# A change to a kernel

A Trainium2 kernel in Tile. Each change is traced through the code before it is run; then its result is given, and at the end why.

## The inputs

From the reference program:

~~~python
D_MODEL = 1024
BATCH = 1
SEQ = 512
DEPTH = 2
GRID_W = 64
CTX_LEN = 256
N_MOD = 6
FFN_HIDDEN = -(-8 * D_MODEL // (3 * 256)) * 256
NORM_EPS = 1e-6
FOURIER_WIDTH = D_MODEL // 2
FOURIER_GROUPS = 4
FOURIER_GROUP_DIM = FOURIER_WIDTH // FOURIER_GROUPS
SSD_HEAD_DIM = 64
SSD_INNER = 3 * D_MODEL // 2
SSD_HEADS = SSD_INNER // SSD_HEAD_DIM
SSD_GROUPS = 4
SSD_HEADS_PER_GROUP = SSD_HEADS // SSD_GROUPS
SSD_STATE = 128
SSD_CONV = 5
SSD_CHUNK = 128
SSD_XBC = SSD_INNER + 2 * SSD_GROUPS * SSD_STATE
DT_MIN = 0.001
DT_MAX = 0.1
EVEN_IN = FOURIER_WIDTH + SSD_INNER + SSD_XBC + 2 * SSD_HEADS
EVEN_SPLIT = [FOURIER_WIDTH, FOURIER_WIDTH + SSD_INNER, FOURIER_WIDTH + SSD_INNER + SSD_XBC]
EVEN_OUT = FOURIER_WIDTH + SSD_INNER
ATTN_HEADS = D_MODEL // 128
ATTN_QK_DIM = 64
ATTN_V_DIM = 2 * ATTN_QK_DIM
QK_WIDTH = ATTN_HEADS * 2 * ATTN_QK_DIM
ATTN_WIDTH = ATTN_HEADS * ATTN_V_DIM
ATTN_SCALE = ATTN_QK_DIM ** -0.5
Q_BLOCK = 128
ROPE_BASE = 10000.0
~~~

The reference program's inputs, by name, type and shape:

~~~text
x: float32 [1, 512, 1024]
c: float32 [1, 1024]
ctx: float32 [1, 256, 1024]
c_ctx: float32 [1024]
mod_w: float32 [2, 1024, 6144]
mod_b: float32 [2, 6144]
norm_g: float32 [2, 4, 1024]
ffn_w_gate: float32 [2, 1024, 2816]
ffn_w_up: float32 [2, 1024, 2816]
ffn_w_down: float32 [2, 2816, 1024]
ev_w_in: float32 [1, 1024, 4656]
ev_conv_w: float32 [1, 5, 2560]
ev_conv_b: float32 [1, 2560]
ev_dt_bias: float32 [1, 2, 24]
ev_a_log: float32 [1, 2, 24]
ev_d_skip: float32 [1, 2, 24]
ev_gnorm_g: float32 [1, 1536]
ev_w_out: float32 [1, 2048, 1024]
od_w_in: float32 [1, 1024, 4096]
od_lambda: float32 [1, 4, 64]
od_subln_g: float32 [1, 128]
od_conv_w: float32 [1, 31, 512]
od_conv_b: float32 [1, 512]
od_cnorm_g: float32 [1, 512]
od_cnorm_b: float32 [1, 512]
od_w_out: float32 [1, 1536, 1024]
~~~

## The kernel

This version passes the check below. Parts that the changes do not touch are left out, as marked.

~~~python
import math
from contextlib import ExitStack
import concourse.bass as bass
import concourse.tile as tile
from concourse import mybir
from concourse._compat import with_exitstack
F32 = mybir.dt.float32
F32R = mybir.dt.float32r
I32 = mybir.dt.int32
AF = mybir.ActivationFunctionType
ALU = mybir.AluOpType
AX = mybir.AxisListType
PSUM = bass.MemoryType.PSUM
DRAM = bass.MemoryType.DRAM
SUB, ADD, MUL = ALU.subtract, ALU.add, ALU.mult
SEQ = 512
CTX = 256
T = SEQ + CTX
KT = 8
NH = 22
EPS = 1e-6
GW = 384
CW = 772
FILL_LEAD = 1.0
SG_M, SG_N = 768, 896
LAMBDA_INIT = 0.8 - 0.6 * math.exp(-0.3)
SCALE = 64 ** -0.5
V_C = 0
V_MODB = 16
V_NORMG = V_MODB + 96
V_CW5 = V_NORMG + 64
V_CB5 = V_CW5 + 100
V_GN = V_CB5 + 20
V_CW31 = V_GN + 12
V_CB31 = V_CW31 + 124
V_CNG = V_CB31 + 4
V_CNB = V_CNG + 4
V_SUB = V_CNB + 4
V_N = V_SUB + 1
C_N = 128 * 5 + 4
UI_F = 0
UI_XBC = 4
UI_Z = 24
UI_DT = 36
UO_Q = 0
UO_K = 8
UO_V = 16
UO_U = 24
@with_exitstack
def backbone_kernel(ctx, tc, xt, vec, dtrow, dskip, lam, w_mod, w_gate, w_up, w_down, w_in0, w_out0, w_in1, w_out1,
                    consts, dft_c, dft_l, rope, segbg, w_conv, out):
    nc = tc.nc
    def pool(es, name, bufs=1, space=None, side=None):
        kw = {}
        if space is not None:
            kw["space"] = space
        if space is not DRAM:
            kw["reuse_waits"] = "tile"
        if side is not None:
            kw["side"] = side
        return es.enter_context(tc.tile_pool(name=name, bufs=bufs, **kw))
    dram = pool(ctx, "dram", 1, DRAM)
    cst = pool(ctx, "cst")
    big = pool(ctx, "big")
    vecs = cst.tile([128, V_N], F32, name="vecs")
    nc.sync.dma_start(out=vecs, in_=vec)
    cs = cst.tile([128, C_N], F32, name="cs")
    nc.scalar.dma_start(out=cs, in_=consts)
    ident = cs[:, 0:128]
    mask2 = cs[:, 128:384].rearrange("p (a b) -> p a b", a=2)
    upper = cs[:, 128:256]
    lower = cs[:, 256:384]
    ones = cs[:, 384:512]
    sel = cs[:, 512:640]
    qmask = cs[:, 640:644]
    eps = cst.tile([128, 1], F32, name="eps")
    nc.vector.memset(eps, EPS)
    newt = cst
    def vcol(off, n=1):
        return vecs[:, off:off + n]
    def f32(ap):
        return ap.bitcast(F32)
    def split(raw, hi, lo, eng=None):
        nc.scalar.copy(hi, raw)
        (eng or nc.vector).tensor_tensor(out=lo, in0=raw, in1=f32(hi), op=SUB)
    class Weights:
        def __init__(self, es, raw, n, pool_every=0, haste=0):
            self.haste = haste
            self.p = pool(es, "wp", side="right")
            self.raw_bufs, self.n, self.every, self.count = raw, n, pool_every, 0
        def raw(self, src, n=1024):
            r = self.p.tile([128, 1024], F32, tag="raw", name="raw", bufs=self.raw_bufs)
            self.last = nc.sync.dma_start(out=r[:, 0:n], in_=src).ins
            return r
        def unit(self, src):
            r = self.r = self.raw(src)
            w = self.p.tile([128, 2, 1024], F32R, tag="w", name="w", bufs=self.n)
            hi, lo = w[:, 0], w[:, 1]
            self.count += 1
            with tc.high_priority(offset=self.haste):
                split(r, hi, lo, nc.gpsimd if self.every and self.count % self.every == 0 else None)
            return hi, lo
    def mm3(parts, lhs, rhs, start, stop):
        (lh, ll), (rh, rl) = lhs, rhs
        for i, (a, b) in enumerate(((lh, rh), (lh, rl), (ll, rh))):
            for dst, sl in parts:
                last = nc.tensor.matmul(dst, a, b[:, sl], start=(start and i == 0), stop=(stop and i == 2))
        return last.ins
    LAT, CTXS, ALL = slice(0, SEQ), slice(SEQ, T), slice(0, T)
    BLK = [slice(0, 256), slice(256, 512), slice(512, 768)]
    def parts(ps, nt=T):
        r = [(ps[:, LAT], LAT)]
        if nt == T:
            r.append((ps[:, CTXS], CTXS))
        return r
    def proj(dst, unit, xh, xl):
        hi, lo = unit
        hi = hi.rearrange("p (k m) -> p k m", k=KT)
        lo = lo.rearrange("p (k m) -> p k m", k=KT)
        for k in range(KT):
            mm3(dst, (hi[:, k, :], lo[:, k, :]), (xh[:, k, :], xl[:, k, :]), k == 0, k == KT - 1)
    def proj_blocks(ps, unit, xh, xl, nt):
        for b in BLK[:nt // 256]:
            proj([(ps[:, b], b)], unit, xh, xl)
    mod = cst.tile([128, 2, 2, 6, KT], F32, name="mod")
    silw = cst.tile([128, 2 * KT + 30], F32, name="silw")
    nc.vector.memset(silw[:, 2 * KT:], 0.0)
    silc = silw[:, 0:2 * KT].rearrange("p (k w) -> p k w", w=2)
    gate_g = cst.tile([128, 2, 2, 2, KT], F32, name="gate_g")
    in_g = cst.tile([128, 2, 2, 2, KT], F32, name="in_g")
    nc.scalar.activation(silc, vcol(V_C, 16).rearrange("p (k w) -> p k w", w=2), AF.Silu)
    def mod_done(l, w, j):
        if j in (1, 4):
            n = 0 if j == 1 else 2
            nc.vector.scalar_tensor_tensor(out=in_g[:, l, w, j // 3, :], in0=mod[:, l, w, j, :], scalar=1.0,
                                           in1=vcol(V_NORMG + l * 32 + n * 8, 8), op0=ADD, op1=MUL)
        if j in (2, 5):
            n = 1 if j == 2 else 3
            nc.vector.tensor_tensor(out=gate_g[:, l, w, j // 3, :], in0=mod[:, l, w, j, :],
                                    in1=vcol(V_NORMG + l * 32 + n * 8, 8), op=MUL)
    def mod_vec(modp, psum1, l, j, nb):
        ps = psum1()
        for k in range(KT):
            raw = modp.tile([128, 1024], F32, tag="mraw", name="mraw", bufs=nb)
            nc.sync.dma_start(out=raw, in_=w_mod[l, j, k])
            mod_quarters(ps, silw[:, 2 * k:2 * k + 32], raw, k == 0, k == KT - 1)
            yield
        mrow = modp.tile([128, 256], F32, tag="mraw", name="mrow", bufs=nb)
        yield from mod_rows(mrow, ps, l, j, 2)
    def mod_vec1(load, acc, row, psum1, j):
        for k in range(KT):
            raw = load(w_mod[1, j, k])
            c = silc[:, k, 0:1]
            if k == 0:
                nc.vector.tensor_scalar(out=acc, in0=raw, scalar1=c, scalar2=None, op0=MUL)
            else:
                nc.vector.scalar_tensor_tensor(out=acc, in0=raw, scalar=c, in1=acc, op0=MUL, op1=ADD)
            if k < KT - 1:
                yield
        ps = psum1()
        mod_quarters(ps, ones[:, 0:32], acc, True, True)
        drain(mod_rows(row(), ps, 1, j, 1))
        yield
    def mod_quarters(ps, still, raw, start, stop):
        for q in range(4):
            nc.tensor.matmul(ps[32 * q:32 * q + 32, 0:256], still, raw[:, q * 256:q * 256 + 256], start=start,
                             stop=stop)
    def mod_rows(mrow, ps, l, j, n):
        nc.scalar.copy(mrow, ps[:, 0:256])
        yield
        for h in range(2):
            nc.tensor.transpose(ps[:, 256 + h * 128:384 + h * 128], mrow[:, h * 128:h * 128 + 128], ident)
        mt = ps[:, 256:512].rearrange("p (h q c) -> p q h c", h=2, q=4)
        for w in range(n):
            nc.vector.tensor_tensor(out=mod[:, l, w, j, :].rearrange("p (q h) -> p q h", h=2), in0=mt[:, :, :, w],
                                    in1=vcol(V_MODB + l * 48 + j * 8, 8).rearrange("p (q h) -> p q h", h=2), op=ADD)
            mod_done(l, w, j)
        yield
    def chain(*gens):
        for g in gens:
            yield from g
    def step(gen, n=1):
        for _ in range(n):
            if next(gen, "end") == "end":
                return
    def step_after(gen, n, after):
        with ExitStack() as st:
            for i in after:
                st.enter_context(tc.issue_after(i))
            step(gen, n)
    def drain(gen):
        for _ in gen:
            pass
    def bk(r, n):
        return r.unsqueeze(1).to_broadcast([128, n, 256])
    nrm = {2: 1, 3: 2048}
    def rsqrt(y, src, count):
        n = src.shape[-1]
        vt = newt.tile([128, 2, 4], F32, tag="vt", name="vt", bufs=3)
        v, t = vt[:, 0, 0:n], vt[:, 1, 0:n]
        yi = y.bitcast(I32)
        nc.vector.tensor_scalar(out=v, in0=src, scalar1=1.0 / count, scalar2=EPS, op0=MUL, op1=ADD)
        nc.vector.tensor_scalar(out=yi, in0=v.bitcast(I32), scalar1=-0.5, scalar2=0x5f1ffff9, op0=MUL, op1=ADD)
        for a, b in ((-0.703952253, 1.68191439), (-0.50000016, 1.50000048)):
            nc.vector.scalar_tensor_tensor(out=t, in0=v, scalar=a, in1=y, op0=MUL, op1=MUL)
            nc.vector.tensor_tensor(out=t, in0=t, in1=y, op=MUL)
            nc.vector.scalar_tensor_tensor(out=y, in0=t, scalar=b, in1=y, op0=ADD, op1=MUL)
    def rstd(psum1, sq, count):
        for r in rstd_stages(psum1, sq, count):
            pass
        return r
    fence = [None]
    nqp = [None]
# ... lines 214 to 237 stand in the diff
        r = nrm[0].tile([128, nrm[1]], F32, tag="nr", name="nr", bufs=512 // nrm[1])[:, 0:n]
        nc.scalar.copy(r, ps2[:, 0:n])
        yield r
    def squares(src, sq=None):
        if sq is None:
            sq = nrm[0].tile([128, nrm[3]], F32, tag="sq", name="sq", bufs=nrm[2])
            sq = sq[:, 0:2048].rearrange("p (k t) -> p k t", k=KT)
        for a in range(0, KT, 2):
            nc.scalar.activation(sq[:, a:a + 2], src[:, a:a + 2], AF.Square)
        return sq
    def sums(src):
        sq = nrm[0].tile([128, 2048], F32, tag="sq", name="sq", bufs=1).rearrange("p (k t) -> p k t", k=KT)
        for a in range(0, KT, 2):
            nc.scalar.activation(sq[:, a:a + 2], src[:, a:a + 2], AF.Square)
            if a:
                nc.vector.tensor_tensor(out=sq[:, 0:2], in0=sq[:, 0:2], in1=sq[:, a:a + 2], op=ADD)
        return sq
    def scale_rows(t, src, r):
        for e, a, b in ((nc.vector, 0, 5), (nc.gpsimd, 5, KT)):
            e.tensor_tensor(out=t[:, a:b], in0=src[:, a:b], in1=bk(r, b - a), op=MUL)
    KG = 4
    turned = []
    def affine1(t, l, w, half):
        g, m = in_g[:, l, w, half], mod[:, l, w, 3 * half]
        for k in range(4):
            nc.vector.tensor_scalar(out=t[:, k], in0=t[:, k], scalar1=g[:, k:k + 1], scalar2=m[:, k:k + 1],
                                    op0=MUL, op1=ADD)
        for k in range(4, KT):
            nc.scalar.activation(t[:, k], t[:, k], AF.Identity, scale=g[:, k:k + 1], bias=m[:, k:k + 1])
    def affine2(t, xh, xl):
        act = nc.scalar.copy(xh[:, 0:4], t[:, 0:4])
        nc.vector.tensor_tensor(out=xl[:, 0:4], in0=t[:, 0:4], in1=f32(xh[:, 0:4]), op=SUB)
        nc.vector.tensor_copy(xh[:, 4:8], t[:, 4:8])
        dve = nc.vector.tensor_tensor(out=xl[:, 4:6], in0=t[:, 4:6], in1=f32(xh[:, 4:6]), op=SUB)
        pool_ = nc.gpsimd.tensor_tensor(out=xl[:, 6:8], in0=t[:, 6:8], in1=f32(xh[:, 6:8]), op=SUB)
        turned[:] = [dve.ins, act.ins, pool_.ins]
    def affine(t, l, w, half, xh, xl):
        affine1(t, l, w, half)
        affine2(t, xh, xl)
    def gate(t, src, g):
        for k in range(KG, KT):
            nc.scalar.activation(t[:, k], src[:, k], AF.Copy, scale=g[:, k:k + 1])
    def scale_both(t, src, g, r, half):
        if half:
            nc.vector.tensor_tensor(out=t[:, KG:KT], in0=t[:, KG:KT], in1=bk(r, KT - KG), op=MUL)
            return
        for k in range(KG):
            nc.vector.scalar_tensor_tensor(out=t[:, k], in0=src[:, k], scalar=g[:, k:k + 1], in1=r, op0=MUL, op1=MUL)
    def shift_split(t, m, xh, xl):
        for k in range(KT):
            c = m[:, k:k + 1]
            if k in (2, 5):
                nc.vector.tensor_scalar(out=xh[:, k], in0=t[:, k], scalar1=c, scalar2=None, op0=ADD)
            else:
                act = nc.scalar.activation(xh[:, k], t[:, k], AF.Identity, bias=c)
            dve = nc.vector.scalar_tensor_tensor(out=xl[:, k], in0=t[:, k], scalar=c, in1=f32(xh[:, k]), op0=ADD,
                                                 op1=SUB)
        turned[:] = [dve.ins, act.ins]
    def hasty(f):
        def g(self, b, *args):
            with tc.high_priority(offset={0: 400, 256: 300, 512: 200}[b.start]):
                f(self, b, *args)
        return g
    class Turn:
        def __init__(self, o, h, l, half, xh, xl, nl=None, nhalf=None):
            self.o, self.h, self.l, self.half, self.xh, self.xl, self.nl, self.nhalf = o, h, l, half, xh, xl, nl, nhalf
            self.st = {}
        @hasty
        def r1(self, b):
            self.sq = getattr(self, "sq", {})
            o = self.o[:, :, b]
            self.sq[b.start] = squares(o, self.sq.get(b.start))
            gate(o, o, gate_g[:, self.l, b.start // SEQ, self.half])
        @hasty
        def r2a(self, b, psum1):
            self.psum = psum1
            self.st[b.start] = rstd_stages(lambda: self.psum(), self.sq[b.start], 1024, False)
            next(self.st[b.start])
        def r2(self, b, psum1):
            self.r2a(b, psum1)
# ... lines 318 to 327 left out
        def last(self, b, psum1, between, out):
# ... lines 329 to 332 left out
            for k in range(KT):
                nc.scalar.activation(o[:, k], o[:, k], AF.Copy, scale=g[:, k:k + 1])
# ... lines 335 to 365 left out
        def whole(self):
            for b in sorted(self.ready, key=lambda b: b.start == 256):
                m = mod[:, self.nl, b.start // SEQ, 3 * self.nhalf]
                for k in range(KT):
                    t = self.o[:, k, b]
                    if k < 5:
                        nc.scalar.activation(t, t, AF.Identity, bias=m[:, k:k + 1])
# ... lines 373 to 425 left out
    with ExitStack() as es:
# ... lines 427 to 432 left out
        np_ = nrm[0] = pool(esn, "n0", side="right")
        nrm[1] = 256
# ... lines 435 to 445 left out
        def norm_x(b):
            x = x0[:, :, b]
            sq = sums(x)
            ps = psmm(2)
            halves = [ps[:, 512:768], ps[:, 0:512]]
            st = rstd_stages(lambda: halves.pop(0), sq[:, 0:2], 1024)
# ... lines 452 to 457 left out
        def scaled(b):
            g = in_g[:, 0, b.start // SEQ, 0]
            for h in range(2):
                ks = slice(4 * h, 4 * h + 4)
                for k in range(4 * h, 4 * h + 4):
                    if k % 4 < 2:
                        nc.scalar.activation(x0[:, k, b], x0[:, k, b], AF.Identity, scale=g[:, k:k + 1])
# ... lines 465 to 469 left out
        def shifted(b):
            m = mod[:, 0, b.start // SEQ, 0]
            for k in range(KT):
# ... lines 473 to 475 left out
                else:
                    nc.scalar.activation(x0[:, k, b], x0[:, k, b], AF.Identity, bias=m[:, k:k + 1])
# ... lines 478 to 482 left out
        def mod_raw(j, k):
            tag = ("mraw", "mraw", "mraw", "macc0", "macc1")[k % 5]
            raw = modp.tile([128, 1024], F32, tag=tag, name="mraw", bufs=3 if k % 5 < 3 else 1)
            return raw, nc.sync.dma_start(out=raw, in_=w_mod[0, j, k]).ins
# ... lines 487 to 490 left out
        def mod_turn(mps, j):
            mrow = np_.tile([128, 256], F32, tag="mrow", name="mrow", bufs=1)
            for h, e in enumerate((nc.vector.tensor_copy, nc.scalar.copy)):
                e(mrow[:, h * 128:h * 128 + 128], mps[:, h * 128:h * 128 + 128])
                turn = nc.tensor.transpose(mps[:, 256 + h * 128:384 + h * 128], mrow[:, h * 128:h * 128 + 128],
                                           ident).ins
# ... lines 497 to 545 left out
        for i in range(2):
            nc.tensor.transpose(pb[:, 2 * i:2 * i + 2], brow[:, i * 128:i * 128 + 128], ident[0:2, 0:2])
# ... lines 548 to 555 left out
        after = list(turned)
# ... lines 557 to 559 left out
        def row(i):
            return rows[:, i, :].unsqueeze(1).to_broadcast([128, 6, 48])
        def dt_stage():
            def t288(name, tag=None):
                return tp.tile([128, 6, 48], F32, tag=tag or name, name=name)
            dr = tp.tile([48, T], F32, tag="at", name="dr")
            for w, sl in enumerate((LAT, CTXS)):
                nc.scalar.activation(dr[:, sl], ps_dt[0:48, sl], AF.Identity, bias=hbias[0:48, 0, w:w + 1])
            yield
            pt = psum1()[:, 0:288].rearrange("p (c h) -> p c h", c=6)
            for c in range(6):
                nc.tensor.transpose(pt[:, c, :], dr[:, c * 128:c * 128 + 128], ident[0:48, 0:48])
# ... lines 572 to 574 left out
            nc.scalar.activation(e, e, AF.Exp, scale=-1.0)
# ... lines 576 to 596 left out
            nc.tensor.matmul(pe.rearrange("p c h -> p (c h)"), ones, dta.rearrange("p c h -> p (c h)"),
# ... lines 598 to 606 left out
            for c in range(6):
                nc.tensor.transpose(pq[0:48, c * 128:c * 128 + 128], acs[:, c, :], ident)
            at = [p.tile([48, T], F32R, tag=t, name="at", bufs=1) for p, t in ((tp, "at"), (fp, "yo"))]
            split(pq[0:48, :], *at)
            for i, p in enumerate(at):
# ... lines 612 to 625 left out
        def f_split(ps, head=None):
# ... lines 627 to 630 left out
            else:
                for w, sl in enumerate((LAT, CTXS)):
                    c = hbias[:, head, w:w + 1]
                    nc.scalar.activation(fh[:, sl], ps[:, sl], AF.Identity, bias=c)
# ... lines 635 to 692 left out
    with ExitStack() as es:
# ... lines 694 to 724 left out
        def xbc_unit(G, i):
# ... lines 726 to 740 left out
            nc.scalar.activation(co, cin[:, 2:2 + CW], AF.Identity, scale=vcol(V_CW5 + ti * 5 + 2),
                                 bias=vcol(V_CB5 + ti))
# ... lines 743 to 747 left out
        def xbc_tok(G, i, co):
            dst, q = (G.xtok, i) if i < 3 else (G.btok, 0)
            for h in range(2):
                pt = ps1()
                for c in range(3):
                    o = coff(h * 3 + c)
                    nc.tensor.transpose(pt[:, c * 128:c * 128 + 128], co[:, o:o + 128], ident)
# ... lines 755 to 768 left out
        def states(G, c, d, s_in):
            xe = sq_.tile([128, GW], F32, tag="xe", name="xe", bufs=2)
            for a in range(2):
                hs = slice(a * 192, a * 192 + 192)
                nc.gpsimd.tensor_tensor(out=heads(xe[:, hs]), in0=heads(G.xtok[:, c, hs]),
                                        in1=hv(tend, c, G.g, d)[:, a].unsqueeze(2).to_broadcast([128, 3, 64]), op=MUL)
# ... lines 775 to 779 left out
            else:
                for a in range(2):
                    hs = slice(a * 192, a * 192 + 192)
                    nc.gpsimd.tensor_tensor(out=heads(so[:, hs]), in0=heads(s_in[:, hs]),
                                            in1=hv(cdec, c, G.g, d)[:, a].unsqueeze(2).to_broadcast([128, 3, 64]),
# ... lines 785 to 787 left out
        def decay(G, c, a):
            g = G.g
            r0 = (2 * g + a) * 6
            if a == 0:
# ... lines 792 to 795 left out
                nc.vector.tensor_tensor(out=G.cb2, in0=pcb[:, 0:128].unsqueeze(1).to_broadcast([128, 2, 128]),
# ... lines 797 to 809 left out
            for h in range(3):
                nc.scalar.activation(w[:, h, :], G.cb2[:, 0], AF.Identity, scale=dtt[:, c, r0 + h:r0 + h + 1])
# ... lines 812 to 815 left out
            nc.scalar.activation(ex, ex, AF.Exp, scale=-1.0)
# ... lines 817 to 824 left out
        def ssd_y(G, c, sf, sb):
# ... lines 826 to 828 left out
            nc.gpsimd.tensor_tensor(out=heads(t3), in0=heads(G.xtok[:, c, :]),
                                    in1=dsks[:, g * 6:g * 6 + 6].unsqueeze(2).to_broadcast([128, 6, 64]), op=MUL)
            for d, s in ((0, sf), (1, sb)):
# ... lines 832 to 836 left out
                for a in range(2):
                    hs = slice(a * 192, a * 192 + 192)
                    nc.vector.tensor_tensor(out=heads(t[:, hs]), in0=heads(po[:, hs]),
                                            in1=hv(eac, c, g, d)[:, a].unsqueeze(2).to_broadcast([128, 3, 64]), op=MUL)
# ... lines 841 to 850 left out
        def ssd_out(G, cs_):
            a, b = min(cs_), max(cs_) + 1
            nc.scalar.activation(G.ms[:, a:b], G.ms[:, a:b], AF.Sqrt, bias=eps, scale=1.0 / GW)
            nc.vector.reciprocal(G.ms[:, a:b], G.ms[:, a:b])
            for c in cs_:
# ... lines 856 to 858 left out
                for i in range(3):
                    nc.tensor.transpose(pt[:, i * 128:i * 128 + 128], yg[:, i * 128:i * 128 + 128], ident)
                if G.g == 3:
                    nc.vector.tensor_tensor(out=state["y3"][:, :, c * 128:c * 128 + 128],
                                            in0=pt[:, 0:GW].rearrange("p (i n) -> p i n", i=3),
                                            in1=vcol(V_GN + G.g * 3, 3).unsqueeze(2).to_broadcast([128, 3, 128]),
# ... lines 865 to 867 left out
                nc.vector.tensor_tensor(out=yt, in0=pt[:, 0:GW].rearrange("p (i n) -> p i n", i=3),
                                        in1=vcol(V_GN + G.g * 3, 3).unsqueeze(2).to_broadcast([128, 3, 128]), op=MUL)
# ... lines 870 to 952 left out
        for g in range(4):
# ... lines 954 to 957 left out
            else:
# ... lines 959 to 961 left out
                cp = nrm[0] = pool(es, "cp", side="right")
                nqp[0] = cst
# ... lines 964 to 977 left out
            for i, _ in enumerate(ssd(groups[g])):
                at = 0.5 * (i + 1) if i < 5 else i - 2.5
                while done < len(fills) and spent < total * (at + FILL_LEAD) / 15.5 and fills[done][1] <= i:
# ... lines 981 to 997 left out
    def pre0(psum1, head):
        c, a, b = BLK[2], BLK[0], BLK[1]
        t = turn0
        nqp[0] = None
# ... lines 1002 to 1022 left out
    class Quarters:
        def __init__(self, es, raw_bufs, n):
            self.p, self.raw_bufs, self.n = pool(es, "wp", side="right"), raw_bufs, n
        def raw(self, src):
            r = self.p.tile([128, 1024], F32, tag="raw", name="raw", bufs=self.raw_bufs)
            self.last = nc.sync.dma_start(out=r, in_=src).ins
# ... lines 1029 to 1066 left out
    def ffn(l, xh, xl, nt, pre, extra, post, spare):
        with ExitStack() as es:
            hp = nrm[0] = pool(es, "hp")
            nrm[1], nrm[3] = 256, 6 * 384
# ... lines 1071 to 1080 left out
            def temps():
                return hp.tile([128, nrm[3]], F32, tag="sq", name="temps", bufs=1).rearrange("p (a t) -> p a t", a=6)
# ... lines 1083 to 1116 left out
            def product(u, name):
                ps = bank()[:, 0:n]
                xh_, xl_ = ops[name]
                for k in range(4):
                    at = mm3([(ps, slice(0, n))], [w[:, k * 128:k * 128 + 128] for w in u],
                             (xh_[:, k, :], xl_[:, k, :]), k == 0, k == 3)
                after[:] = [at]
# ... lines 1124 to 1174 left out
                    if w:
                        between()
                    if (w, i) in hps or i == 0:
                        for j in range(2):
                            if (w, i + j) in hps:
                                bs = hps[w, i + j]
                            else:
                                bs = [bank() for _ in range(nt // 512 + (nt > 512))]
                                whole(rows(bs), wts.unit(mat[l, i + j]))
                            for p, s in rows(bs):
                                part(j, s, p)
                    else:
                        strassen(i, part)
                    if i:
                        background()
                for j in range(2):
                    split(sg[:, j], *y_parts(i + j))
            def down(acc, units, ys, first, sls, ms=range(KT)):
                for m in ms:
                    for s in sls:
                        ps = bank()[:, 0:s.stop - s.start]
                        for i, (u, y) in enumerate(zip(units, ys)):
                            mm3([(ps, s)], column(u, m), y, i == 0, i == len(units) - 1)
                        if first:
                            nc.scalar.copy(acc[:, m, s], ps)
                        else:
                            nc.vector.tensor_tensor(out=acc[:, m, s], in0=acc[:, m, s], in1=ps, op=ADD)
            sls = [h0, h1] if nt == T else [LAT]
            def y_parts(i):
                k = 4 * (i >= NH - 2) + 2 * (i % 2)
                return hid[:, k, 0:nt], hid[:, k + 1, 0:nt]
            def down_pair(i):
                units = [wts.halves(r) for r in loads.pop(0)]
                load_next()
                down(acc, units, [y_parts(i), y_parts(i + 1)], i == 0, sls)
            hidden(0, lambda: None)
            load_next()
            ops.update(strassen_inputs(t, xh, xl, nt, hid, spare()))
            acc = big.tile([128, KT, T], F32, tag="S0", name="facc")
            for i in range(2, NH, 2):
                hidden(i, lambda: down_pair(i - 2) if i < NH - 2 else None)
            last = []
            for j in range(2):
                ra, rb = loads.pop(0)
                last += [wts.halves(ra), wts.halves(rb, modp if j else None)]
                load_next()
            kept = [y_parts(i) for i in range(NH - 4, NH)]
            drain(gen)
            post(acc, psum1, lambda b, ms=range(KT): down(acc, last, kept, False, [b], ms))
    def extra0(modp, psum1):
        return chain(mod_vec(modp, psum1, 0, 5, 4), *[mod_vec(modp, psum1, 1, j, 4) for j in range(2)])
    turns = {}
    def post0(acc, psum1, accb):
        xh2 = big2.tile([128, KT, T], F32R, tag="F0", name="xh2")
        xl2 = big2.tile([128, KT, T], F32R, tag="F1", name="xl2")
        res = big2.tile([128, KT, T], F32, tag="R", name="res0")
        for blk in BLK:
            nc.scalar.dma_start(out=res[:, :, blk], in_=rd[:, :, blk])
        t = turns[1] = Turn(acc, res, 0, 1, xh2, xl2, 1, 0)
        a, b, c = BLK
        accb(a)
        t.r1(a)
        def fenced(blk, ms):
            with tc.issue_after(fence[0]):
                accb(blk, ms)
        accb(b, range(2))
        t.r2a(a, psum1)
        fenced(b, range(2, 3))
        t.r2b(a)
        fenced(b, range(3, KT))
        t.r1(b)
        t.q2(a)
        nc.scalar.dma_start(out=rd[:, :, a], in_=res[:, :, a])
        fenced(c, range(1))
        t.p1a(a, psum1)
        fenced(c, range(1, 2))
        t.p1b(a)
        t.r2a(b, psum1)
        fenced(c, range(2, 3))
        t.r2b(b)
# ... lines 1255 to 1263 stand in the diff
    turn1 = turns[1]
    xh2, xl2 = turn1.xh, turn1.xl
    with ExitStack() as es:
        lp = nrm[0] = pool(es, "lp")
        nrm[1] = 512
        es2 = ExitStack()
        lp2 = pool(es2, "lp2")
        psp = pool(es, "ps", 1, PSUM)
        wts = Weights(es, 2, 3, 3, 0)
        def ps1():
            return psp.tile([128, 512], F32, tag="mm", name="ps_mm", bufs=2)
        def ps2():
            return psp.tile([128, 512], F32, tag="at", name="ps_at", bufs=2)
        rt = lp2.tile([128, 2, SEQ], F32, name="rt")
        nc.scalar.dma_start(out=rt, in_=rope)
        lm = lp2.tile([128, 4, 64], F32, tag="kr", name="lm", bufs=2)
        nc.scalar.dma_start(out=lm, in_=lam.partition_broadcast(128))
        lq = lp2.tile([128, 2, 64], F32, tag="kr", name="lq", bufs=2)
        ls = lp.tile([128, 2], F32, name="ls")
        for i in range(2):
            nc.vector.tensor_tensor(out=lq[:, i], in0=lm[:, 2 * i], in1=lm[:, 2 * i + 1], op=MUL)
        nc.vector.tensor_reduce(out=ls, in_=lq, axis=AX.X, op=ADD)
        nc.scalar.activation(ls, ls, AF.Exp)
        lamc = lp.tile([128, 1], F32, name="lamc")
        nc.vector.scalar_tensor_tensor(out=lamc, in0=ls[:, 0:1], scalar=LAMBDA_INIT, in1=ls[:, 1:2], op0=ADD, op1=SUB)
        yk = {}
        ysl = big.tile([128, 12, SEQ], F32R, tag="S1", name="ysl")
        slots = list(range(4))
        def tile_y(k):
            j = slots.pop(0)
            yk[k] = (ysl[:, 2 * j, :], ysl[:, 2 * j + 1, :], j)
            return yk[k][:2]
        def take_y(k):
            if k >= 8:
                split(cvs[k - 8], *tile_y(k))
            hi, lo, j = yk.pop(k)
            return hi, lo, j
        def glu(i):
            pa, pg = ps1(), ps1()
            for p, w in ((pa, UO_U + i), (pg, UO_U + 4 + i)):
                proj([(p, LAT)], wts.unit(w_in1[w]), xh2, xl2)
            glu_gate(i, pa, pg)
        def glu_gate(i, pa, pg):
            sg = lp2.tile([128, SEQ], F32, tag="rs", name="sg", bufs=1)
            nc.scalar.activation(sg, pg, AF.Sigmoid)
            vp = lp2.tile([128, SEQ + 32], F32, tag="vp", name="vp", bufs=2)
            nc.gpsimd.memset(vp[:, 0:15], 0.0)
            nc.gpsimd.memset(vp[:, 527:544], 0.0)
            nc.vector.tensor_tensor(out=vp[:, 15:527], in0=sg, in1=pa, op=MUL)
            nc.sync.dma_start(out=vd[i], in_=vp)
            x = sxf[:, XB[i % 2]].rearrange("p (g n) -> p g n", g=4)
            for t in range(4):
                nc.sync.dma_start(out=x[32 * t:32 * t + 32, :, :],
                                  in_=vd[i].rearrange("(g c) n -> c g n", c=32)[:, :, t:t + XN])
            vps.append((i, x))
        def conv():
            i, x = vps.pop(0)
            w = wts.raw(w_conv[i]).rearrange("p (m g c) -> p m g c", m=8, g=4)
            ps = ps1()
            for m in range(8):
                for g in range(4):
                    nc.tensor.matmul(ps[32 * g:32 * g + 32, :], w[:, m, g, :], x[:, g, 4 * m:4 * m + SEQ],
                                     start=(m == 0), stop=(m == 7))
            nc.scalar.activation(cvs[i], ps, AF.Identity, bias=vcol(V_CB31 + i))
        def colsum(ts, tag):
            a = lp2.tile([128, SEQ], F32, tag=tag, name="ca", bufs=1)
            b = lp.tile([128, SEQ], F32, tag="sq", name="cb", bufs=1)
            nc.gpsimd.tensor_tensor(out=a, in0=ts[0], in1=ts[1], op=ADD)
            nc.vector.tensor_tensor(out=b, in0=ts[2], in1=ts[3], op=ADD)
            nc.vector.tensor_tensor(out=a, in0=a, in1=b, op=ADD)
            return a
        def conf_mean():
            a = colsum(cvs, "rs")
            ps = ps1()
            nc.tensor.matmul(ps, ones, a, start=True, stop=True)
            mean = lp2.tile([128, SEQ], F32, tag="rs", name="mean", bufs=1)
            nc.scalar.mul(mean, ps, 1.0 / 512)
            sqs = []
            for i in range(4):
                nc.gpsimd.tensor_tensor(out=cvs[i], in0=cvs[i], in1=mean, op=SUB)
# ... lines 1344 to 1347 left out
        def conf_norm(sq):
            r = rstd(ps1, sq.unsqueeze(1), 512)
            for i in range(4):
                nc.gpsimd.tensor_tensor(out=cvs[i], in0=cvs[i], in1=r, op=MUL)
                nc.scalar.activation(cvs[i], cvs[i], AF.Silu, scale=vcol(V_CNG + i), bias=vcol(V_CNB + i))
# ... lines 1353 to 1370 left out
        def head_q(H, ps=None):
# ... lines 1372 to 1378 left out
            for c in range(2):
                nc.scalar.activation(H.qa[c][HF[c], :], qr[HF[c], :], AF.Copy, scale=SCALE)
# ... lines 1381 to 1390 left out
        def head_k(H, ps=None):
# ... lines 1392 to 1400 left out
        def head_v(H, ps=None):
# ... lines 1402 to 1407 left out
            for a in range(2):
                pv = ps1()[:, 0:GW]
                for c in range(3):
                    cl = slice((3 * a + c) * 128, (3 * a + c) * 128 + 128)
                    nc.tensor.transpose(pv[:, c * 128:c * 128 + 128], vt[:, cl], ident)
                sl = slice(a * GW, a * GW + GW)
                split(pv, H.vh[:, sl], H.vl[:, sl])
        def scores(H, qb):
            qsl = slice(qb * 128, qb * 128 + 128)
            H.p, sms = [], []
            pSs = [psp.tile([128, T], F32, tag="S", name="ps_S", bufs=2) for c in range(2)]
# ... lines 1419 to 1425 left out
            for c, pS in enumerate(pSs):
# ... lines 1427 to 1430 left out
                nc.scalar.activation(p, pS, AF.Exp, bias=mx, accum_out=sm)
# ... lines 1432 to 1437 left out
            nc.scalar.activation(p1, p1, AF.Identity, scale=s1)
            nc.vector.scalar_tensor_tensor(out=p0, in0=p0, scalar=s0, in1=p1, op0=MUL, op1=SUB)
            return p0
        def turn_w(H, qb, p0):
# ... lines 1442 to 1445 left out
            for a in range(2):
                pw = ps2()[:, 0:GW]
                for c in range(3):
                    cl = slice((3 * a + c) * 128, (3 * a + c) * 128 + 128)
                    nc.tensor.transpose(pw[:, c * 128:c * 128 + 128], p0[:, cl], ident)
                split(pw.rearrange("p (c n) -> p c n", c=3), H.wh[:, 3 * a:3 * a + 3, dst],
                      H.wl[:, 3 * a:3 * a + 3, dst])
        def mix_v(H, qp):
            po = ps2()[:, 0:256]
# ... lines 1455 to 1461 left out
        def sub_norm(H, sl):
            sq = lp.tile([128, SEQ], F32, tag="sq", name="sq", bufs=1)[:, 0:sl.stop - sl.start]
            od = H.od[:, sl]
            nc.scalar.activation(sq, od, AF.Square)
            st = rstd_stages(ps2, sq.unsqueeze(1), 128)
# ... lines 1467 to 1482 left out
        hps = [ps1(), ps1(), ps2()]
# ... lines 1484 to 1487 left out
            hps.append(psp.tile([128, T], F32, tag="S", name="ps_S", bufs=2))
# ... lines 1489 to 1492 left out
        turn1.psum = ps2
        turn1.r2b(c)
        head1(a)
        turn1.p2(b, ps2)
        turn1.q2(c)
        head1(b)
        turn1.p2(c, ps2)
# ... lines 1500 to 1531 left out
            n, done = len(fills), 0
            for qb in range(4):
                p0 = scores(H, qb)
                step(mods, 2 if h < 4 else 0)
                while done < n and done < (qb + 1) * n / 4:
                    fills[done]()
                    done += 1
                flush()
                late.append(lambda H=H, qb=qb, p0=p0: turn_w(H, qb, p0))
                if qb % 2 == 1:
                    late.append(lambda H=H, qp=qb // 2: mix_v(H, qp))
                    if qb == 3:
                        late.append(lambda H=H: sub_norm(H, LAT))
            if h == 5:
                csq = conf_mean()
            if h == 6:
                conf_norm(csq)
        es2.close()
        lp3 = pool(es, "lp3")
        H = hs[7]
        a, b = BLK[:2]
        xh3 = big2.tile([128, KT, T], F32R, tag="F0", name="xh3")
        xl3 = big2.tile([128, KT, T], F32R, tag="F1", name="xl3")
        cvy = {}
        for j, blk in enumerate((a, b)):
            for i in range(4):
                cvy[j, 8 + i] = (xh3[:, 4 * j + i, CTXS], xl3[:, 4 * j + i, CTXS])
                split(cvs[i][:, blk], *cvy[j, 8 + i])
        h_a = sx[:, 8:12, :].rearrange("p k (a t) -> p (k a) t", a=2)
        nc.scalar.dma_start(out=h_a, in_=rd[:, :, a])
        turn2 = Turn(acc3, Blocks({0: h_a}), 1, 0, xh3, xl3, 1, 1)
        turn2.sq = {0: lp3.tile([128, KT, 256], F32, name="sq")}
        def out_half(units, ks_, j):
            ys = [cvy[j, k] if k > 7 else tuple(y[:, (a, b)[j]] for y in yk[k][:2]) for k in ks_]
            for m2 in range(0, KT, 2):
                ps = ps1().rearrange("p (m n) -> p m n", m=2)
                for m in (m2, m2 + 1):
                    for i, (u, y) in enumerate(zip(units, ys)):
                        c = slice((m - m2) * 128, (m - m2) * 128 + 128)
                        mm3([(ps[:, m - m2], slice(0, 256))], [w[:, m2 // 2, c] for w in u], y, i == 0,
                            i == len(ks_) - 1)
                half = acc3[:, m2:m2 + 2, (a, b)[j]]
                nc.vector.tensor_tensor(out=half, in0=half, in1=ps, op=ADD)
        def units(ks_):
            return [[w.rearrange("p (k n) -> p k n", n=256) for w in wts.unit(w_out1[k])] for k in ks_]
        p0 = scores(H, 0)
        out_half(units((8, 9)), (8, 9), 0)
        flush()
        turn_w(H, 0, p0)
        p1 = scores(H, 1)
        out_half(units((10, 11)), (10, 11), 0)
        flush()
        turn_w(H, 1, p1)
        mix_v(H, 0)
        p2 = scores(H, 2)
        u456 = units((4, 5, 6))
        sub_norm(H, a)
        out_half(u456, (4, 5, 6), 0)
        u7 = (xh3[:, 0:4, CTXS], xl3[:, 0:4, CTXS])
        split(wts.raw(w_out1[7]).rearrange("p (k n) -> p k n", n=256), *u7, nc.gpsimd)
        flush()
        out_half([u7], (7,), 0)
        turn2.r1(a)
        turn_w(H, 2, p2)
        p3 = scores(H, 3)
        turn2.r2(a, ps2)
        out_half(u456, (4, 5, 6), 1)
        turn_w(H, 3, p3)
        mix_v(H, 1)
        turn2.q2(a)
        with tc.high_priority(offset=400):
            sub_norm(H, b)
        out_half(units((8, 9)), (8, 9), 1)
        with tc.high_priority(offset=400):
            flush()
        turn2.p1(a, ps2)
        out_half(units((10, 11)), (10, 11), 1)
        turn2.p2(a)
        out_half([u7], (7,), 1)
    res = big2.tile([128, KT, T], F32, tag="R", name="res1")
# ... lines 1612 to 1617 stand in the diff
        nc.scalar.dma_start(out=res[:, :, a], in_=h_a)
        turn2.q2(b)
        head(a)
        turn2.p2(b, psum1)
        head(b)
        return turn2.whole()
    def spare1():
        return tuple((xh3[:, i:i + 4, CTXS], xl3[:, i:i + 4, CTXS]) for i in (0, 4))
    def post1(acc, psum1, accb):
        t = Turn(acc, res, 1, 1, None, None)
        a, b = BLK[:2]
        accb(a)
        t.r1(a)
        accb(b, range(6))
        t.r2a(a, psum1)
        accb(b, range(6, KT))
        t.last(b, psum1, lambda: t.r2b(a, out, nc.scalar), out)
    ffn(1, xh3, xl3, SEQ, pre1, lambda *a: iter(()), post1, spare1)
_OUTS = [((128, 8, 512), 'float32')]
def _tables():
    import numpy as np
    f4 = np.float32
    def dft(n):
        k = np.outer(np.arange(n), np.arange(n)) % n
        a = 2 * np.pi * k / n
        return np.cos(a) / np.sqrt(n), np.sin(a) / np.sqrt(n)
    i = np.arange(128)
    ident = np.eye(128)
    upper = (i[:, None] <= i[None, :])
    lower = (i[:, None] >= i[None, :])
    sel = (i[:, None] % 32 == i[None, :] % 32)
    qm = (i[:, None] // 32 == np.arange(4)[None, :])
    consts = np.concatenate([ident, upper, lower, np.ones((128, 128)), sel, qm], 1).astype(f4)
    c, s = dft(128)
    dft_c = np.concatenate([c, s], 1).astype(f4)
    c, s = dft(512)
    lat = np.concatenate([c, -s], 1).reshape(4, 128, 1024)
    c, s = dft(256)
    cx = np.concatenate([c, -s], 1).reshape(2, 128, 512).transpose(1, 0, 2).reshape(1, 128, 1024)
    dft_l = np.concatenate([lat, cx], 0).astype(f4)
    t = np.arange(512)
    pos = np.stack([t // 64, t % 64], 0).astype(f4)
    inv = (f4(10000.0) ** (-np.arange(16, dtype=f4) * f4(2.0) / f4(32))).astype(f4)
    ang = (pos[:, None, :] * inv[None, :, None]).astype(f4)
    co, si = np.cos(ang).astype(f4), np.sin(ang).astype(f4)
    cos = np.stack([co, co], 1).reshape(64, 512)
    sin = np.stack([-si, si], 1).reshape(64, 512)
    rope = np.stack([np.concatenate([cos, cos], 0), np.concatenate([sin, sin], 0)], 1).astype(f4)
    segbg = np.zeros((128, SG_N), f4)
    segbg[0:2, SG_M:] = -1
    for j in range(12):
        segbg[2 + j, (j % 6) * 128:(j % 6) * 128 + 128] = 1
    return dict(consts=consts, dft_c=dft_c, dft_l=dft_l, rope=np.ascontiguousarray(rope), segbg=segbg)
def _layout(inputs):
    import numpy as np
    i = {k: np.asarray(v) for k, v in inputs.items()}
    def cm(a):
        return a.reshape(-1, 128).T
    def units(w):
        k, n = w.shape
        return np.ascontiguousarray(w.reshape(k // 128, 128, n // 128, 128).transpose(2, 1, 0, 3)).reshape(
            n // 128, 128, 1024)
    r = {}
    x = np.concatenate([i['x'][0], i['ctx'][0]], 0)
    r['xt'] = np.ascontiguousarray(x.T.reshape(8, 128, 768).transpose(1, 0, 2))
    order = np.arange(48).reshape(2, 8, 3).transpose(1, 0, 2).reshape(-1)
    xo = []
    for g in range(4):
        xo += [3 * g, 3 * g + 1, 3 * g + 2, 12 + g, 16 + g]
    cw = i['ev_conv_w'][0].T.reshape(20, 128, 5)[xo].transpose(1, 0, 2).reshape(128, 100)
    cb = cm(i['ev_conv_b'][0])[:, xo]
    cw31 = i['od_conv_w'][0].T.reshape(4, 128, 31).transpose(1, 0, 2).reshape(128, 124)
    cc = np.stack([cm(i['c'][0]), cm(i['c_ctx'])], 2).reshape(128, 16)
    r['vec'] = np.ascontiguousarray(np.concatenate(
        [cc, cm(i['mod_b'].reshape(-1)), cm(i['norm_g'].reshape(-1)), cw, cb, cm(i['ev_gnorm_g'][0]), cw31,
         cm(i['od_conv_b'][0]), cm(i['od_cnorm_g'][0]), cm(i['od_cnorm_b'][0]), cm(i['od_subln_g'][0])], 1))
    r['dtrow'] = np.stack([i['ev_dt_bias'][0].reshape(-1)[order], i['ev_a_log'][0].reshape(-1)[order]])
    r['dskip'] = i['ev_d_skip'][0]
    r['lam'] = i['od_lambda'][0]
    r['w_mod'] = np.ascontiguousarray(i['mod_w'].reshape(2, 8, 128, 6, 1024).transpose(0, 3, 1, 2, 4))
# ... lines 1698 to 1717 left out
def kernel(**inputs):
# ... lines 1719 to 1726 left out
    for name in _INS:
        a = _np.ascontiguousarray(data[name])
        arrays[f"in_{name}_dram"] = a
        args.append(nc.dram_tensor(f"in_{name}_dram", a.shape, _mybir.dt.from_np(a.dtype), kind="ExternalInput").ap())
    for i, (shape, dtype) in enumerate(_OUTS):
        dt = _mybir.dt.from_np(_np.dtype(dtype))
        args.append(nc.dram_tensor(f"out_{i}_dram", shape, dt, kind="ExternalOutput").ap())
# ... lines 1734 to 1738 left out
~~~

## The check

Each version is built for the chip and then run in the instruction-level simulator with its race detector on. The run must end, and the outputs must be finite and agree with the reference within bounds. A version can fail by a data race, a semaphore race, a deadlock, NaN or inf, wrong values, a read of memory that it has not written, or a refusal by the build. The simulator fills memory that was never written with NaN and refuses most reads of bytes that still belong to an earlier tile. Tile gives a tile its slot at its first write; tiles of one tag take their slots in the order in which the code first writes them, while other ready work may be reordered; a deadlock over slots is found when the kernel is built.

## Change 1, to the kernel above

~~~diff
--- before.py
+++ after.py
@@ -214,24 +214,37 @@
     def rstd_stages(psum1, sq, count, copy=True):
         n = sq.shape[-1]
         ps = psum1()
-        kt = sq.shape[1]
-        for h in range(n // 128):
-            for k in range(kt):
-                at = nc.tensor.matmul(ps[:, h:h + 1], sq[:, k, h * 128:h * 128 + 128], ones[:, 0:1], start=(k == 0),
-                                      stop=(k == kt - 1))
+        kt, w = sq.shape[1], n // 4
+        if kt == 1:
+            for h in range(n // 128):
+                at = nc.tensor.matmul(ps[:, h:h + 1], sq[:, 0, h * 128:h * 128 + 128], ones[:, 0:1], start=True,
+                                      stop=True)
+            w = n // 128
+        for k in range(kt if kt > 1 else 0):
+            for i in range(4):
+                at = nc.tensor.matmul(ps[32 * i:32 * i + 32, 0:w], ones[:, 0:32], sq[:, k, i * w:i * w + w],
+                                      start=(k == 0), stop=(k == kt - 1))
         fence[0] = at.ins
-        q = (nqp[0] or nrm[0]).tile([128, 4], F32, tag="nq", name="nq", bufs=2)[:, 0:n // 128]
+        if kt == 1:
+            q = nrm[0].tile([128, 4], F32, tag="nq1", name="nq", bufs=2)[:, 0:w]
+        else:
+            q = (nqp[0] or nrm[0]).tile([128, 64], F32, tag="nq", name="nq", bufs=1 if nqp[0] else 2)
         if count == 1024:
-            nc.scalar.activation(q, ps[:, 0:n // 128], AF.Sqrt, bias=eps, scale=1.0 / count)
+            nc.scalar.activation(q, ps[:, 0:w], AF.Sqrt, bias=eps, scale=1.0 / count)
             nc.vector.reciprocal(q, q)
         else:
-            rsqrt(q, ps[:, 0:n // 128], count)
+            rsqrt(q, ps[:, 0:w], count)
         yield None
         ps2 = psum1()
-        for h in range(n // 128):
-            at = nc.tensor.matmul(ps2[:, h * 128:h * 128 + 128], q[:, h:h + 1].to_broadcast([128, 128]), ident,
-                                  start=True, stop=True)
-        fence[0] = at.ins
+        if kt == 1:
+            for h in range(w):
+                nc.tensor.matmul(ps2[:, h * 128:h * 128 + 128], q[:, h:h + 1].to_broadcast([128, 128]), ident,
+                                 start=True, stop=True)
+        else:
+            for i in range(4):
+                at = nc.tensor.matmul(ps2[:, i * w:i * w + w], ones[32 * i:32 * i + 1, :], q[32 * i:32 * i + 1, :],
+                                      start=True, stop=True)
+            fence[0] = at.ins
         if not copy:
             yield ps2[:, 0:n]
             return
@@ -1255,9 +1268,8 @@
         t.p2(a)
         fenced(c, range(3, KT))
         t.r1(c)
-        held, nrm[0] = nrm[0], cst
+        nqp[0] = cst
         t.r2a(c, psum1)
-        nrm[0] = held
         t.q2(b)
         nc.scalar.dma_start(out=rd[:, :, b], in_=res[:, :, b])
     ffn(0, xh, xl, T, pre0, extra0, post0, spare0)
@@ -1612,6 +1624,7 @@
     nc.scalar.dma_start(out=res[:, :, b], in_=rd[:, :, b])
     turn2.h = Blocks({0: h_a, 256: res[:, :, b]})
     def pre1(psum1, head):
+        nqp[0] = None
         a, b = BLK[:2]
         turn2.r1(b)
         turn2.r2(b, psum1)
~~~

### Trace

1. The diff, hunk by hunk.
- Hunk 1 (`rstd_stages`): for `kt == 1` the old path stays, with `q` under a new tag "nq1" in `nrm[0]`. For `kt > 1` the first stage becomes four column-tile matmuls into `ps[32*i:32*i+32, 0:w]`, `w = n // 4`. `q` becomes [128, 64], tag "nq", with `bufs` 1 in `cst` or 2 in `nrm[0]`. The second stage becomes four K=1 matmuls from partitions 0, 32, 64, 96 into columns of `ps2`. `fence[0]` is no longer set after stage two when `kt == 1`.
- Hunk 2 (`post0`): the swap of `nrm[0]` to `cst` around `t.r2a(c, psum1)` is replaced by `nqp[0] = cst`, left set.
- Hunk 3 (`pre1`): `nqp[0] = None` at entry.

2. Which callers take which path. `norm_x` passes `sq[:, 0:2]`: kt = 2, n = 256, count 1024. `Turn.r2a` passes `squares(...)`: kt = 8, n = 256, count 1024. `conf_norm` and `sub_norm` pass `sq.unsqueeze(1)`: kt = 1, n = 512 or 256. So every printed kt > 1 call has w = 64, and `q` of [128, 64] matches `ps[:, 0:w]`. The `Turn` methods p1, p1a and `last` are left out, so their shapes are not visible.

3. The kt == 1 path. With n = 512, w = 4, `q = [:, 0:4]`, `rsqrt` uses `vt[:, 0, 0:4]`, and stage two loops h = 0..3 into `ps2[:, 0:512]`. With n = 256, w = 2. `range(kt if kt > 1 else 0)` is empty. Instructions and operands equal the old ones. The tag "nq1" costs 2 small slots in `lp`. `fence[0]` is read in the printed code only by `fenced` in `post0`, after kt = 8 calls, which still set it in both stages. Nothing changes in values here.

4. Stage one, kt > 1. Do the four accumulation groups in one bank clear each other's bits? The matmul is `ps[32*i:32*i+32, 0:64]`, stationary `ones[:, 0:32]` (K = 128, M = 32), moving `sq[:, k, 64i:64i+64]`.
- k = 0: i = 0 starts on partitions 0-31, i = 1 on 32-63, i = 2 on 64-95, i = 3 on 96-127.
- k = 3: all four accumulate; k = 7 (or 1 for `norm_x`): all four stop.
The Trainium skill, "PSUM — Partial Sum Buffer", states that a starting matmul clears the written-bits only in the quadrants it writes, and that different column tiles may use one bank at once on disjoint partitions. Each group owns one quadrant, so no group disturbs another. The result: partition 32i + r, column j holds the sum of squares of token 64i + j. All 128 partitions × 64 columns are written before `nc.scalar.activation(q, ps[:, 0:w], AF.Sqrt, ...)` reads them, and `reciprocal(q, q)` follows on a tracked tile.

5. Stage two, values. The matmul is `ps2[:, 64i:64i+64]`, stationary `ones[32i:32i+1, :]` (K = 1, M = 128), moving `q[32i:32i+1, :]` (N = 64). Output [m, 64i + j] = q[32i, j], the reciprocal root for token 64i + j on every partition. i = 0 fills columns 0-63, i = 1 64-127, i = 2 128-191, i = 3 192-255. That is the layout the old code gave in `ps2[:, 0:256]`. Each has `start=True`, which clears bits of the whole bank and leaves the data of earlier columns, and nothing accumulates. Both operands are SBUF fp32 and start on the same partition, 0/32/64/96; `ones` is `cs[:, 384:512]`, loaded on all 128 partitions. The arithmetic is right if the writes land.

6. Stage two, neighbours on TensorE. Can the four matmuls write one bank at the same time? The Trainium skill, "TensorE: Matmul & The Clock Gate", states that the row of the tile position comes from the start partition of the operands, and that matmuls in distinct row groups run concurrently, starting a few ns apart. Here the positions are rows 0, 32, 64, 96: four different row tiles, issued back to back.
- Destination bytes per partition in `ps2`: 0-255, 256-511, 512-767, 768-1023. All lie within one 2 KiB bank.
- M = 128, so each write covers all four quadrants of that bank.
- For `norm_x`, `halves.pop(0)` gives `ps[:, 512:768]` to stage one and `ps[:, 0:512]` to stage two: again one bank for all four.
The Trainium skill, "PSUM — Partial Sum Buffer", states that different row tiles cannot access one bank at the same time, that software must synchronise them, and that two such writes into one bank × quadrant raise the collision error at 4 or more fp32 columns; these write 64.

7. Is there a line that orders them? The column ranges are disjoint, so no write-after-write dependency on bytes exists between trips i and i + 1. All four read the same finished `q`, so one wait before i = 0 releases all of them. Tile serialises same-bank pairs of two different engines, and gives two TensorE instructions queue order only, which does not separate row tiles. The loop holds no `add_manual_dep`, no separate PSUM tile per i, and no intervening instruction. `fence[0] = at.ins` only feeds `tc.issue_after`, a no-sync edge for later work. In-order start and completion of matmuls do not exclude overlap. The old stage two used `q[:, h:h+1].to_broadcast([128, 128])` and `ident`, both from partition 0 with K = 128, one row tile, so it had no such pair. The pair i = 0, i = 1 is an unordered PSUM bank conflict, first met in the first `norm_x` call.

8. Slots of "nq" in `cst`, bufs 1 (before: 2). In `post0` after `nqp[0] = cst`, `t.r2a(c, psum1)` writes `q`; its reader is `turn1.r2b(c)`. Between them the printed code has `t.q2(b)`, then left-out lines 1484-1492. p1(b) is probably there, since `turn1.p2(b, ps2)` follows `r2b(c)`; if it writes a second "nq" tile in `cst` before `r2b(c)` is issued, one slot could block. Those lines, and lines 964-1022 for the earlier `nqp[0] = cst` window, are left out, so no cycle can be shown.

9. `nqp[0]` stays `cst` through the attention block. `turn2.r2(a, ps2)` and `turn2.p1(a, ps2)` then use the single slot in sequence: r2's two stages finish before `q2(a)` and `p1(a)`, so the slot is released each time. `pre1` resets it, and `hp` holds the later tiles with bufs 2. The tag's `bufs` is 1 for every `cst` use and 2 for every other pool, consistent per pool.

10. Space. "nq" grows from 16 to 256 bytes a tile: 512 bytes in each `nrm[0]` pool, 256 in `cst`. The total cannot be formed from the printed lines, and the growth is small.

11. Weighing. Values, written-bits and initialisation hold (steps 3-5). A slot deadlock or a space refusal at build would come earlier, but neither follows from printed lines. The row-tile conflict of steps 6-7 is present in every kt > 1 call on every schedule, starting with `norm_x`. The forecast is that the race detector reports the four stage-two matmuls as an unordered PSUM bank conflict.

Verdict before the run: it fails with a data race (chance of passing: 17 in 100).

### Result

The version failed with a data race.

~~~text
PsumBankConflict: PSUM bank conflict (core 0): PE WRITE(ps_mm_135) and the earlier PE WRITE(ps_mm_135) both use PSUM bank 2, partitions 0-31, and nothing orders them: the earlier instruction is PE instruction #21 and engine PE is only synchronized with PE instructions through #16. PSUM collision: two Tensor Engine matmuls from different row tiles (stationary operands at SBUF partitions 0 and 32, tiling mode 32x128) write the same PSUM bank quadrant (partitions 0-127 and 0-127) without ordering. The PE array runs different row tiles of one tiling mode concurrently; on trn2 this is NRT error 1004 (PSUM_COLLISION) at 4 or more fp32 columns per matmul and silently wrong sums at 1-2 columns.
Prior Instruction I-165 :  PE Matmult wait:S[DVE_49]>=7 out=[dt.float32@ps_mm_135_set:[[768, 128], [1, 64]]] in=[dt.float32@nq_144_set:[[64, 1], [1, 64]], dt.float32@cs_65_set+384:[[644, 1], [1, 128]]] start_tensor_calc=True stop_tensor_calc=True tile_size=(32, 128) tile_position=(0, 0) 
Current Instruction I-166 :  PE Matmult out=[dt.float32@ps_mm_135_set+64:[[768, 128], [1, 64]]] in=[dt.float32@nq_144_set+2048:[[64, 1], [1, 64]], dt.float32@cs_65_set+20992:[[644, 1], [1, 128]]] start_tensor_calc=True stop_tensor_calc=True tile_size=(32, 128) tile_position=(32, 0) 
~~~

## Trying a fix

Steps 6 and 7 of the trace found this fault. I-165 and I-166 are the stage-two matmuls i = 0 and i = 1: stationary operands at SBUF partitions 0 and 32, both writing PSUM bank 2 of ps_mm_135. All four can use one row tile, as the old stage two did.

~~~diff
--- before.py
+++ after.py
@@ -243,6 +243,6 @@
         else:
             for i in range(4):
-                at = nc.tensor.matmul(ps2[:, i * w:i * w + w], ones[32 * i:32 * i + 1, :], q[32 * i:32 * i + 1, :],
-                                      start=True, stop=True)
+                at = nc.tensor.matmul(ps2[:, i * w:i * w + w], ident[:, 32 * i:32 * i + 1].to_broadcast([128, 128]),
+                                      q, start=True, stop=True)
             fence[0] = at.ins
         if not copy:
~~~

The broadcast column 32i of `ident` is one only at partition 32i, so each K = 128 matmul puts row 32i of `q` on every partition, from one row tile. Stage one writes all 128 rows of `q`, so the zeros meet finite values. The build already passed with these slots and sizes, and the patch adds no tile. What remains is a fault later in the run, such as one tied to the single "nq" slot in `cst`; that looks unlikely. Chance of passing: 88 in 100.

The patched version passed the check.

The run confirms that the four stage-two matmuls now pass the check; the patched version was not run on a chip. The patch cures the fault: full-height operands put all four in one row tile, with no added wait. It keeps the four-part first stage and the [128, 64] `q`. It gives up the K = 1 operands and the overlap of the four row tiles. The printed lines show no other place to mend.

## Why change 1 failed

The rule comes from the Trainium skill, "PSUM — Partial Sum Buffer": different row tiles of one tiling mode must not write one bank and quadrant together, and software must order them. At 64 columns a chip would raise error 1004 (not run). Before the change, `q[:, h:h + 1].to_broadcast([128, 128])` and `ident` spanned 128 rows from partition 0, so all stage-two matmuls used one row tile and queue order was enough.

The trace in hindsight. Steps 6 and 7 decided it, and they hold.

Steps 8 and 9 rested on left-out `Turn` methods and call order, and step 10 formed no total. Step 10's 512 bytes "in each `nrm[0]` pool" is too wide: while `nqp[0]` is `cst`, as step 9 has it through the attention block, "nq" goes to `cst`, so `lp` holds only the small "nq1" tiles. The first result settles the doubts about the build: the version built and reached the simulator, so there was no slot deadlock and no space refusal. The patched version keeps `bufs=1 if nqp[0] else 2` and the four column-tile matmuls of step 4, and it passed. Step 7's "first `norm_x` call" is likely, since the message names no function. Step 5's values for the K = 1 form are not shown by a finished run.

To carry over. When a change slices matmul operands at different start partitions (0, 32, 64, 96), check whether consecutive matmuls write the same PSUM bank and quadrant. Disjoint columns and queue order do not separate different row tiles of one tiling mode.
